# A change to a kernel

A Trainium2 kernel in raw Bass. Each change is traced through the code before it is run; then its result is given, and at the end why.

## The inputs

From the reference program:

~~~python
D_MODEL = 2048
BATCH = 1
SEQ = 256
DEPTH = 1
ATTN_WIDTH = D_MODEL // 2
HEAD_DIM = 64
N_Q_HEADS = ATTN_WIDTH // HEAD_DIM
N_KV_HEADS = 2
GROUP = N_Q_HEADS // N_KV_HEADS
KV_WIDTH = N_KV_HEADS * HEAD_DIM
WINDOW = 128
BLOCK = 128
RNN_WIDTH = D_MODEL - ATTN_WIDTH
RNN_HEAD_DIM = 128
N_RNN_HEADS = RNN_WIDTH // RNN_HEAD_DIM
CHUNK = 64
MIX_WIDTH = ATTN_WIDTH + RNN_WIDTH
D_FF = 4 * D_MODEL
IN_WIDTH = ATTN_WIDTH + 2 * KV_WIDTH + 4 * RNN_WIDTH
SPLITS = tuple(int(s) for s in np.cumsum([ATTN_WIDTH, KV_WIDTH, KV_WIDTH,
                                           RNN_WIDTH, RNN_WIDTH, RNN_WIDTH]))
EPS = 1e-6
DEPTH_2 = 2
MIX = D_MODEL
D_MLA = MIX // 2
D_CONV = MIX - D_MLA
N_HEADS = 8
NOPE_DIM = 128
ROPE_DIM = 64
V_DIM = D_MLA // N_HEADS
QK_DIM = NOPE_DIM + ROPE_DIM
Q_LORA = 512
KV_LORA = 256
ROPE_THETA = 10000.0
Q_BLOCK = 128
CONV_K = 31
IN_COLS = Q_LORA + KV_LORA + ROPE_DIM + D_MLA + 2 * D_CONV + D_CONV
_drawn_inputs = setup_inputs
def setup_inputs(seed=0):
    out = dict(first_inputs(seed))
    for name, value in second_inputs(seed + 1).items():
        if name != "x":
            out[name + "_2"] = value
    return out
def setup_inputs(seed=0):
    import zlib
    import numpy as np
    out = dict(_drawn_inputs(seed))
    spreads = {}
    factors = {'rnn_lb_logits': 8.0,
     'ada_b_2': 4.919,
     'norm_g_2': 3.803,
     'q_lat_g_2': 8.0,
     'kv_lat_g_2': 8.0,
     'q_norm_g_2': 8.0,
     'k_norm_g_2': 8.0,
     'glu_b_2': 8.0,
     'dw_b_2': 8.0,
     'conv_ln_g_2': 5.493,
     'conv_ln_b_2': 8.0,
     'b_pw_2': 8.0}
    for name, (base, spread) in spreads.items():
        noise = np.random.default_rng([zlib.crc32(name.encode()), seed]).standard_normal(out[name].shape)
        drawn = base * np.exp(spread * noise) if base else spread * noise
        out[name] = __import__('jax').numpy.asarray(drawn.astype(out[name].dtype))
    for name, factor in factors.items():
        out[name] = (out[name] * factor).astype(out[name].dtype)
    return out
~~~

## The kernel

This version passes the check below. Parts that the changes do not touch are left out, as marked.

~~~python
from contextlib import ExitStack
import numpy as np
import concourse.bass as bass
from concourse import mybir
F32 = mybir.dt.float32
F32R = mybir.dt.float32r
U32 = mybir.dt.uint32
I32 = mybir.dt.int32
ACT = mybir.ActivationFunctionType
ALU = mybir.AluOpType
AX = mybir.AxisListType
EPS = 1e-6
# ... lines 13 to 20 left out
def columns():
    at, out = 0, {}
# ... lines 23 to 38 left out
    return out, at
def constants():
    p = np.arange(128)
    q = np.arange(128)
    out = {}
    out["ident"] = np.eye(128)
    out["ones"] = np.ones((128, 128))
    out["half0"] = np.repeat((p < 64)[:, None], 32, 1) * 1.0
    rot = np.zeros((128, 128))
    for base in (0, 64):
        for i in range(32):
# ... lines 50 to 56 stand in the diff
    hotr[64:, 1] = 1.0
    out["hotr"] = hotr
    t = q[:, None]
    dist = np.concatenate([t - p[None, :], t + 128 - p[None, :], t - p[None, :]], 1).astype(np.float64)
    out["dist"] = np.where((dist >= 0) & (dist < 128), dist, -MASKED * 1e4)
    causal = np.concatenate([t - p[None, :], t + 128 - p[None, :], t - p[None, :]], 1)
# ... lines 63 to 66 left out
        tt = np.array([b * 2 * m + m + i for b in range(64 // m) for i in range(m)])[None, :]
# ... lines 68 to 70 left out
def constant_places():
    at, out = 0, {}
# ... lines 73 to 90 left out
        self.e, self.signals, self.passed = e, signals, {}
    def wait_ge(self, name, value):
        if self.passed.get(name, 0) < value:
            self.passed[name] = value
            self.e.wait_ge(self.signals[name], value)
class Course:
# ... lines 97 to 102 left out
    def small_bank(self):
        self.turn += 1
        if 4 + self.turn % 4 == self.held:
            self.turn += 1
        return 4 + self.turn % 4
# ... lines 108 to 153 left out
        self.pair, self.taken, self.before, self.done = pair, taken, before, first + count
        self.staggered, self.onto = staggered, onto
def weight_course(t):
# ... lines 157 to 177 left out
    def spread(n, *parts):
# ... lines 179 to 183 left out
        for q, c in enumerate(fresh):
            chunks.append(c)
            for _ in range((q + 1) * n // len(fresh) - q * n // len(fresh)):
                layer, third, k = adaptive.pop(0)
                at = 128 * (48 * layer + 16 * third + k)
# ... lines 189 to 211 left out
    group, first, stored, taken, before = {}, 0, 0, 0, {}
    for tensor, g, k0, k1, kts, w, pair in order:
# ... lines 214 to 220 left out
                mark = ("g_mul", 8 * int(tensor[7]) + 2 * g + 2)
# ... lines 222 to 237 left out
        before[pair] = mark
        group[(tensor, g) if k1 == kts else (tensor, g, "half")] = n
        first += count
    return chunks, group
SIGNALS = (
# ... lines 243 to 256 stand in the diff
    m = {}
    def sb(c, name, shape, dt=F32):
        m[name] = c.enter_context(nc.sbuf_tensor(name, shape, dt))
    sb(ctx, "X", [128, 2, 2048])
    sb(ctx, "HTh", [128, 16, 256], F32R)
# ... lines 262 to 271 left out
    sb(ctx, "HS", [128, 256])
# ... lines 273 to 281 left out
    sb(ctx, "MXB", [128, 256])
# ... lines 283 to 289 left out
        sb(c, "S", [128, 8, 384])
# ... lines 291 to 314 left out
        sb(c, "UV", [128, 8, 286])
        sb(c, "UG", [128, 8, 256])
# ... lines 317 to 329 left out
            sb(d, "R2", [128, 256])
# ... lines 331 to 342 left out
def views(m):
# ... lines 344 to 347 left out
    def cn(name):
        a, n = place[name]
        return m["CN"][:, a:a + n]
# ... lines 351 to 353 left out
def flat(v):
    return v.rearrange("p a b -> p (a b)")
# ... lines 356 to 360 left out
def tensor_program(e, m, signals, plan):
    chunks, group = plan
    pe = Queue(e, signals)
    pk, cn = views(m)
    ident, ones = cn("ident"), cn("ones")
    bank = [m[f"PS{i}"] for i in range(8)]
    free = {}
# ... lines 368 to 372 left out
    course = Course(chunks, split, adaptive)
    def small():
        b = course.small_bank()
        if b in free:
            pe.wait_ge(*free[b])
        return b
    def mm(b, c0, c1, lhs, rhs, st, sp, rows=slice(0, 128)):
        return e.matmul(bank[b][rows, c0:c1], lhs, rhs, start=st, stop=sp, skip_group_check=True)
# ... lines 381 to 389 left out
    def staggered(n, act_h, act_l, ready):
        if n.before:
            pe.wait_ge(*n.before)
        if n.pair >= 2 and not n.onto:
            for b in (2 * n.pair, 2 * n.pair + 1):
                pe.wait_ge(*free[b])
# ... lines 396 to 402 left out
        for j, nk in course.begin(n):
            pe.wait_ge("split", j + 1)
            for kk in range(nk):
                pe.wait_ge(*ready(2 * (j - n.first) + kk))
# ... lines 407 to 414 left out
    def products(n, act_h, act_l, ready, cols=None, rows=None):
        if n.before:
            pe.wait_ge(*n.before)
        if n.pair >= 2 and n.k0 == 0 and not n.onto:
            for b in (2 * n.pair, 2 * n.pair + 1):
                pe.wait_ge(*free[b])
        bk = [bank[2 * n.pair], bank[2 * n.pair + 1]]
        kt = n.k0
        for j, nk in course.begin(n):
            wh, wl, w = m[f"WH{j % NHL}"], m[f"WL{j % NHL}"], n.width
            pe.wait_ge("split", j + 1)
            for kk in range(nk):
                pe.wait_ge(*ready(kt))
# ... lines 428 to 434 left out
                    e.matmul(out, sh, al, start=False, stop=False, skip_group_check=True)
                    op = e.matmul(out, sl, ah, start=False, stop=final, skip_group_check=True)
                for tt in range(2) if rows else ():
                    op = row_products(bk, cols, rows, tt, ah, al, wh, wl, kk * w, first, final)
                kt += 1
# ... lines 440 to 445 stand in the diff
        for _ in range(n):
            mm(b, 0, 128, ident, ident, True, True)
    def tile_of(name, first=0):
        return lambda kt: m[name][:, first + kt, :]
    hidden = tile_of("HTh"), tile_of("HTl")
    def turn(q):
        for kt in range(16):
# ... lines 453 to 458 left out
            for tt in range(2):
                op = e.transpose(bank[b][:, 128 * tt:128 * tt + 128],
                                 m["X" if q == 1 else "Y"][:, tt, 128 * kt:128 * kt + 128], ident)
# ... lines 462 to 477 left out
    def attention():
        QA, KA, VA, S = m["QA"], m["KA"], m["VA"], m["S"]
        PT = Y[:, 0, 0:1536].rearrange("p (a b) -> p a b", a=4)
        for g in range(2):
            while ("query", g) not in flags:
                yield
            for n in range(26):
                if n < 8 and n % 2 == 0:
# ... lines 486 to 492 left out
                    for k, (lo, b) in enumerate(zip((0, 64), pair)):
                        mm(b, 128, 384, QA[lo:lo + 64, j, 128:256], KA[lo:lo + 64, :], False, True).then_inc(
                            signals["score"], 1)
                        free[b] = ("score_in", 8 * g + n + k + 1)
                if 15 <= n < 23:
                    h = PAIRS[n - 15]
                    b = small()
                    pe.wait_ge("probs", 4 * g + h // 2 + 1)
                    for c in range(3):
                        op = e.transpose(bank[b][:, 128 * c:128 * c + 128], S[:, h, 128 * c:128 * c + 128], ident)
                    op.then_inc(signals["pt_mm"], 1)
                    free[b] = ("pt", 8 * g + n - 14)
                if 18 <= n < 26 and n % 2 == 0:
                    b = small()
                    pe.wait_ge("pt", 8 * g + n - 16)
                    for c0, c1, v, first, final in ((0, 0, 0, True, True), (128, 128, 0, False, False),
                                                    (128, 256, 1, False, True)):
                        for k, lo in enumerate((0, 64)):
                            op = mm(b, c0, c0 + 128, VA[:, v, lo:lo + 64], PT[:, (n - 18 + k) % 4, c1:c1 + 128], first,
                                    final, slice(lo, lo + 64))
                    op.then_inc(signals["pv"], 1)
                    free[b] = ("oa", 4 * g + (n - 18) // 2 + 1)
                yield
        yield
# ... lines 517 to 525 stand in the diff
    def recurrence():
        KK = m["KK"]
        for hh in range(2):
            while ("proj", hh) not in flags:
                yield
            qr = flat(m["QR"][:, 4 * hh:4 * hh + 4, :])
            for n in range(20):
                if n == 4:
                    for half in range(2):
# ... lines 535 to 537 left out
                        for i in range(4):
                            a = 512 * half + 128 * i
                            op = mm(b, 128 * i, 128 * i + 128, KK[:, a:a + 128], qr[:, a:a + 128], i == 0, i == 3)
                        op.then_inc(signals["r_diag"], 1)
                        free[b] = ("r_att", 10 * hh + 2 + half)
# ... lines 543 to 561 left out
    def head_outputs():
        HS, SR = m["HS"], m["S"][:, :, 0:256]
        VR = Y[:, 1, :].rearrange("p (t d) -> p t d", t=2)
        for hh in range(2):
            AD = flat(m["FR"][:, 4 * hh:4 * hh + 4, :]).rearrange("p (g t) -> p g t", g=8)
            for n in range(7):
                for i in range(2 * n, 2 * n + 2) if n < 2 else ():
# ... lines 569 to 574 left out
                    mm(b, 0, 128, v0, AD[:, 2 * i, :], True, True)
                    mm(b, 128, 256, v0, m["AXX"][:, hh, i, :], False, False)
                    mm(b, 128, 256, v1, AD[:, 2 * i + 1, :], False, True).then_inc(signals["r_head"], 1)
                    free[b] = ("r_out", 4 * hh + i + 1)
                if n == 3:
                    b = small()
# ... lines 581 to 598 stand in the diff
                yield
    def attention_half():
        while side_a in course.strands or side_r in course.strands:
            yield
        yield
        yield
# ... lines 605 to 608 left out
    def key_latents(L):
        for n in range(6):
            if n == 1:
                b = small()
                pe.wait_ge("l_sq", 2 * L + 1)
                for i in range(2):
                    op = mm(b, 0, 256, ones, VT[:, i, :], i == 0, i == 1)
# ... lines 616 to 628 left out
    def heads(L):
        QP, KV, HS, SQR = m["QP"], m["KV"], m["HS"], m["SQR"]
        for u, rope, turns in ((2 * L, 1, 1), (2 * L + 1, 4, 5)):
            while u % 2 and ("queries", L) not in flags:
                yield
            for n in range(11):
# ... lines 635 to 642 left out
                if 1 <= n < 5:
                    pe.wait_ge("h_sq", 4 * u + n)
                    for k, h in enumerate((n - 1, n + 3)):
                        at, r = 32 * (h // 2), h % 2
# ... lines 647 to 650 left out
                for i in range(2 * n - 4, min(2 * n - 2, rope)) if n in (2, 3) else ():
                    r = small()
                    pe.wait_ge("h_gain", u + 1)
                    mm(r, 0, 256, cn("rot"), QP[:, i, :] if u % 2 else KV[:, 2, :], True, True).then_inc(
# ... lines 655 to 658 left out
                if n in (6, 8):
                    pair = [small(), small()]
                    pe.wait_ge("h_ms", u + 1)
                    for k in range(2):
                        for i, r in enumerate(pair, n - 6):
                            at = 32 * i
# ... lines 665 to 672 left out
    def attend(L):
# ... lines 674 to 677 left out
        for n in range(26):
            if n % 2 == 0 and n < 16:
# ... lines 680 to 688 left out
                mm(b, 128, 384, qp[:, 128:256], kp, False, True).then_inc(signals["a_score"], 1)
                free[b] = ("a_in", 8 * L + h + 1)
            if n % 2 == 0 and 6 <= n < 22:
# ... lines 692 to 694 left out
                for c in range(3):
                    op = e.transpose(bank[b][:, 128 * c:128 * c + 128], S2[:, h, 128 * c:128 * c + 128], ident)
                op.then_inc(signals["a_tp"], 1)
                free[b] = ("a_pt", 8 * L + h + 1)
            if n % 2 == 0 and 8 <= n < 24:
# ... lines 700 to 703 left out
                mm(b, 0, 128, v0, p[:, 0:128], True, True)
                mm(b, 128, 256, v0, p[:, 128:256], False, False)
                mm(b, 128, 256, v1, p[:, 256:384], False, True).then_inc(signals["a_pv"], 1)
                free[b] = ("a_out", 8 * L + h + 1)
            yield
    def channel_norm(L, taps):
# ... lines 710 to 730 stand in the diff
        for _ in range(10):
            yield
        b = small()
        pe.wait_ge("ada_col", 3 * L + 3)
        e.transpose(bank[b][0:16, 0:128], m["MODC"][:, L, 2, :], ident).then_inc(signals["g_mm"], 1)
        free[b] = ("g_col", L + 1)
# ... lines 737 to 775 left out
    for half in range(2):
        ready = lambda kt: ("up_l", 16 * half + kt // 2 + 1)
# ... lines 778 to 783 left out
    for L in range(2):
# ... lines 785 to 819 left out
        both = (lambda kt: m["OH"][:, kt, :] if kt < 8 else HTh[:, kt - 8, :],
                lambda kt: m["OL"][:, kt, :] if kt < 8 else HTl[:, kt - 8, :],
                lambda kt: ("o_l", 4 * L + kt // 2 + 1) if kt < 8 else ("p_l", 8 * L + kt // 2 + 1))
# ... lines 823 to 827 left out
def vector_program(e, m, signals, plan):
    chunks, group = plan
    dve = Queue(e, signals)
    pk, cn = views(m)
    ident = cn("ident")
    mask_words = cn("masks").bitcast(U32)
    bank = [m[f"PS{i}"] for i in range(8)]
    X, Y, ST, HTh, HTl, VT = m["X"], m["Y"], m["ST"], m["HTh"], m["HTl"], m["VT"]
    MODC, HS, MXB = m["MODC"], m["HS"], m["MXB"]
    col = columns()[0]
    def tt(name, out, a, b, op):
        return e.tensor_tensor(out, a, b, op).then_inc(signals[name], 1)
# ... lines 840 to 856 left out
    course = Course(chunks, split, adaptive)
    def small():
        return bank[course.small_bank()]
# ... lines 860 to 893 left out
    wide = []
    flags = set()
    def attention():
        S, MX, SM = m["S"], m["MX"], m["SM"]
        RB, OA = MXB, m["QA"]
        def pairs(v):
            return v.rearrange("p (k j) -> p k j", k=2)
        for g in range(2):
# ... lines 902 to 904 left out
            for n in range(26):
                if 1 <= n <= 8:
                    i = PAIRS[n - 1]
                    slope = float(np.exp2(np.float32(-8.0 * (4 * g + i % 4 + 8 * (i // 4) + 1) / 16)))
                    dve.wait_ge("cn", 16)
                    dve.wait_ge("score", 8 * g + n)
                    if g:
                        dve.wait_ge("pt_mm", n)
                    e.scalar_tensor_tensor(S[:, i, :], cn("dist"), -slope, pair[(n - 1) % 2][:, 0:384], ALU.mult,
                                           ALU.add).then_inc(signals["score_in"], 1)
                if n < 8 and n % 2 == 0:
                    pair = [small(), small()]
                if n == 8:
                    dve.wait_ge("score_in", 8 * g + 8)
                    if g:
                        dve.wait_ge("soft_add", 2)
                    e.tensor_reduce(MX[:, 0, :], S[:, :, PARTS[0]], AX.X, ALU.max).then_inc(signals["top"], 1)
                if n == 9:
                    e.tensor_reduce(MX[:, 1, :], S[:, :, PARTS[1]], AX.X, ALU.max).then_inc(signals["top"], 1)
                    dve.wait_ge("sink", 16)
                    for i in range(2):
                        dve.wait_ge("top", 4 * g + i + 1)
                        tt("top", pairs(MX[:, i, :]), pairs(MX[:, i, :]), sink, ALU.max)
                    dve.wait_ge("top", 4 * g + 4)
                    e.tensor_scalar(MX[:, 2:4, :], MX[:, 0:2, :], -1.0, None, ALU.mult).then_inc(
                        signals["top_neg"], 1)
                if n == 10:
                    dve.wait_ge("top_neg", g + 1)
                    for i in range(2):
                        tt("soft_sink", pairs(MX[:, i, :]), sink, pairs(MX[:, 2 + i, :]), ALU.add)
                if n == 14:
                    dve.wait_ge("soft_exp", g + 1)
                    tt("soft_add", SM[:, :, :], SM[:, :, :], MX[:, 0:2, :], ALU.add)
                    dve.wait_ge("soft_add", 2 * g + 1)
                    e.reciprocal(SM[:, :, :], SM[:, :, :]).then_inc(signals["soft_add"], 1)
                    dve.wait_ge("soft_add", 2 * g + 2)
                if n in (14, 15):
                    for h in (4 * (n - 14), 4 * (n - 14) + 2):
                        for i in range(2):
                            op = e.tensor_tensor(S[:, h:h + 2, PARTS[i]], S[:, h:h + 2, PARTS[i]],
                                                 SM[:, i, h:h + 2].rearrange("p (h o) -> p h o", o=1)
                                                 .broadcast_to([128, 2, PARTS[i].stop - PARTS[i].start]), ALU.mult)
                        op.then_inc(signals["probs"], 1)
                if 15 <= n < 23:
                    course.small_bank()
                if 18 <= n < 26 and n % 2 == 0:
                    course.small_bank()
                yield
# ... lines 953 to 958 stand in the diff
        dve.wait_ge("att_ms", 1)
        for i in range(8):
            e.scalar_tensor_tensor(OA[:, i, :], OA[:, i, :], pk("attn_gain")[:, i:i + 1], RB[:, :], ALU.mult,
                                   ALU.mult).then_inc(signals["att_out"], 1)
    def recurrence():
        RES, LB, KK, B, FC = m["RES"], m["LB"], m["KK"], m["B"], m["FC"]
# ... lines 965 to 989 left out
        for hh in range(2):
# ... lines 991 to 1069 left out
    def head_outputs():
        HS = m["HS"]
        GR = Y[:, 0, :].rearrange("p (h t) -> p h t", h=8)
        for hh in range(2):
            OR = m["FR"][:, 4 * hh:4 * hh + 4, :]
            for n in range(7):
                if n < 2:
                    course.small_bank()
                    course.small_bank()
                if n == 3:
# ... lines 1080 to 1094 stand in the diff
                yield
            OR = m["FR"][:, 4 * hh:4 * hh + 4, :]
            dve.wait_ge("r_unit", 2 * hh + 2)
            dve.wait_ge(*group["w_in", 9 + hh].taken)
            e.scalar_tensor_tensor(OR, OR, pk("rnn_gain"), GR[:, 4 * hh:4 * hh + 4, :], ALU.mult, ALU.mult).then_inc(
# ... lines 1100 to 1109 left out
    def rope_tables():
        COS, SIN, KQ = m["COS"], m["SIN"], MXB
# ... lines 1112 to 1118 left out
        e.tensor_copy(SIN[:, :], HS[:, :].bitcast(I32)).then_inc(signals["rope_v"], 1)
# ... lines 1120 to 1160 left out
    def convolution(L, c0):
        UV, UG = m["UV"], m["UG"]
# ... lines 1163 to 1172 left out
    def key_latents(L):
        KV, R2 = m["KV"], m["R2"]
# ... lines 1175 to 1190 left out
    def query_latents(L):
        QL, R2 = m["QN"][:, 0:4, :], m["R2"]
# ... lines 1193 to 1208 left out
    def heads(L):
        KV, HS, SQR, COS, SIN = m["KV"], m["HS"], m["SQR"], m["COS"], m["SIN"]
        for u, rope, turns in ((2 * L, 1, 1), (2 * L + 1, 4, 5)):
# ... lines 1212 to 1218 left out
            for n in range(11):
# ... lines 1220 to 1223 left out
                if n in (3, 4):
                    for i in range(2 * n - 6, min(2 * n - 4, rope)):
                        dve.wait_ge("rope_t", 2)
# ... lines 1227 to 1234 left out
                if n == 5:
# ... lines 1236 to 1240 left out
                    e.reciprocal(HS[:, :], HS[:, :]).then_inc(signals["h_ms"], 1)
                if n == 9:
                    wide = late
# ... lines 1244 to 1254 left out
                if n == 6:
                    wide = [small(), small()]
# ... lines 1257 to 1261 left out
    def attend(L):
# ... lines 1263 to 1266 left out
        for n in range(26):
            if n % 2 and n < 17:
                h = (n - 1) // 2
                dve.wait_ge("a_score", 8 * L + h + 1)
                e.scalar_tensor_tensor(S2[:, h, :], scores[:, 0:384], -1.0, cn("causal"), ALU.mult, ALU.add).then_inc(
# ... lines 1272 to 1276 left out
            if n % 2 == 0 and 4 <= n < 20:
                h = (n - 4) // 2
                dve.wait_ge("a_exp", 8 * L + h + 1)
                e.reciprocal(SM[:, :, h:h + 1], SM[:, :, h:h + 1]).then_inc(signals["a_add"], 1)
# ... lines 1281 to 1285 left out
            if n in (17, 18, 21, 25):
                pair = (17, 18, 21, 25).index(n)
                at = slice(2 * pair, 2 * pair + 2)
                dve.wait_ge("o_h", 4 * L + pair + 1)
                tt("o_l", m["OL"][:, at, :], MG[:, at, :], m["OH"][:, at, :].bitcast(F32), ALU.subtract)
            if n % 2 == 0 and n < 16:
                scores = small()
            if n % 2 == 0 and 6 <= n < 22:
                course.small_bank()
            if n % 2 == 0 and 8 <= n < 24:
                values = small()
            yield
    def channel_norm(L, taps):
# ... lines 1299 to 1321 stand in the diff
            yield
    def gate_rows(L):
        for _ in range(10):
            yield
        course.small_bank()
# ... lines 1327 to 1334 left out
    def sums(n, cg, i):
        cols = slice(512 * cg, 512 * cg + 512)
# ... lines 1337 to 1356 left out
    for c, name in enumerate(("x0", "x0b")):
        at = slice(1024 * c, 1024 * c + 1024)
# ... lines 1359 to 1419 left out
    for half in range(2):
        for g in range(8):
# ... lines 1422 to 1434 left out
            for i in range(2):
                at = slice(4 * g + 2 * i, 4 * g + 2 * i + 2)
# ... lines 1437 to 1465 left out
    for L in range(2):
# ... lines 1467 to 1481 left out
                op = e.scalar_tensor_tensor(m["UV"][:, c0 + f, 30:286],
                                            bank[2 * n.pair + f // 2][:, 256 * (f % 2):256 * (f % 2) + 256],
                                            pk(f"glu_b{L}")[:, c0 + f:c0 + f + 1], m["UG"][:, c0 + f, :], ALU.add,
                                            ALU.mult)
# ... lines 1486 to 1557 left out
def scalar_program(e, m, signals, plan, t):
    chunks, group = plan
    act = Queue(e, signals)
    pk, cn = views(m)
    bank = [m[f"PS{i}"] for i in range(8)]
    X, Y, ST, HTh, HTl, VT = m["X"], m["Y"], m["ST"], m["HTh"], m["HTl"], m["VT"]
    MODC, HS, MXB = m["MODC"], m["HS"], m["MXB"]
# ... lines 1565 to 1572 left out
    course = Course(chunks, split, adaptive)
    def small():
        return bank[course.small_bank()]
    rows = [0]
    EPS_COL, EPS_HEADS = ST[:, 61:62], ST[:, 60:61]
    def row_root(slot, width=1):
        rows[0] += 1
        act.wait_ge("mean", rows[0])
        e.activation(ST[:, slot:slot + width], ST[:, slot:slot + width], ACT.Sqrt, scale=1.0 / 2048.0,
                     bias=EPS_COL).then_inc(signals["root"], 1)
    def root_table():
        e.activation(ST[:, 63:64], ST[:, 62:63], ACT.Sqrt)
    def turn(q):
        L = q - 2
# ... lines 1587 to 1592 left out
        for kt in range(16):
            b = small()
            act.wait_ge("turned", 16 * q + kt + 1)
            if q < 2:
                e.activation(HTh[:, kt, :], b[:, 0:256], ACT.Copy, scale=gain[:, kt:kt + 1]).then_inc(
                    signals["ht_h"], 1)
            else:
                e.activation(HTh[:, kt, :], b[:, 0:256], ACT.Identity, scale=ST[:, kt:kt + 1],
                             bias=MODC[:, L, 0, kt:kt + 1])
                if kt >= 4:
                    act.wait_ge("ht_l", 16 * q + kt - 3)
                e.activation(VT[:, kt % 4, :], b[:, 0:256], ACT.Identity, scale=ST[:, kt:kt + 1],
                             bias=MODC[:, L, 0, kt:kt + 1]).then_inc(signals["ht_v"], 1)
# ... lines 1606 to 1614 left out
    def attention():
        S, MX, SM, OA = m["S"], m["MX"], m["SM"], m["QA"]
        PT = Y[:, 0, 0:1536].rearrange("p (a b) -> p a b", a=4)
        for g in range(2):
            while ("query", g) not in flags:
                yield
            for n in range(26):
# ... lines 1622 to 1624 left out
                for h in range(2 * (n - 10), 2 * (n - 10) + 2) if 10 <= n < 14 else ():
                    act.wait_ge("top_neg", g + 1)
# ... lines 1627 to 1629 left out
                if n == 13:
                    act.wait_ge("soft_sink", 2 * g + 2)
                    e.activation(MX[:, 0:2, :], MX[:, 0:2, :], ACT.Exp).then_inc(signals["soft_exp"], 1)
                if 19 <= n < 27 and n % 2:
                    j = 4 * g + (n - 19) // 2
                    act.wait_ge("pv", j + 1)
                    e.activation(OA[:, j, :], sums[:, 0:256], ACT.Copy).then_inc(signals["oa"], 1)
                if 16 <= n < 24:
                    k = n - 16
                    act.wait_ge("pt_mm", 8 * g + k + 1)
                    if 8 * g + k >= 4:
                        act.wait_ge("pv", 4 * g + k // 2 - 1)
                    e.activation(PT[:, k % 4, :], turned[:, 0:384], ACT.Copy).then_inc(signals["pt"], 1)
# ... lines 1643 to 1645 left out
                    sums = small()
                yield
        act.wait_ge("oa", 8)
        act.wait_ge("pt_mm", 16)
        e.activation(S[:, :, 0:256], OA[:, :, :], ACT.Square).then_inc(signals["att_sq"], 1)
        yield
# ... lines 1652 to 1658 stand in the diff
        LB, B, E0, FC = m["LB"], m["B"], m["E0"], m["FC"]
        act.wait_ge("lb", 1)
        e.activation(LB[:, 0, :], LB[:, 1, :], ACT.Sigmoid).then_inc(signals["lb_sig"], 1)
        def v4(ap):
            return ap.rearrange(V4, h=4, c=4)
        for hh in range(2):
            while ("proj", hh) not in flags:
                yield
            fr = flat(m["FR"][:, 4 * hh:4 * hh + 4, :])
            for n in range(20):
                if n == 0:
# ... lines 1670 to 1673 left out
                    for i in range(4):
                        hd = 4 * hh + i
                        op = e.activation(fr[:, 256 * i:256 * i + 256], fr[:, 256 * i:256 * i + 256], ACT.Identity,
                                          scale=LB[:, 1, hd:hd + 1], bias=LB[:, 0, hd:hd + 1])
# ... lines 1678 to 1702 left out
                if n == 6:
                    act.wait_ge("r_cross", hh + 1)
                    e.activation(m["AXX"][:, hh, :, :].rearrange("p h t -> p (h t)"), cross[:, :], ACT.Copy).then_inc(
# ... lines 1706 to 1714 left out
    def head_outputs():
        HS, SR = m["HS"], m["S"][:, :, 0:256]
        for hh in range(2):
            OR = m["FR"][:, 4 * hh:4 * hh + 4, :]
            for n in range(7):
                for i in range(2 * n - 2, 2 * n) if n in (1, 2) else ():
                    if i == 0:
                        act.wait_ge("att_ss", 1)
                    act.wait_ge("r_head", 4 * hh + i + 1)
                    e.activation(OR[:, i, :], heads_out[i % 2][:, 0:256], ACT.Copy).then_inc(signals["r_out"], 1)
                    act.wait_ge("r_out", 4 * hh + i + 1)
                    e.activation(SR[:, 4 * hh + i, :], OR[:, i, :], ACT.Square).then_inc(signals["r_sq"], 1)
                if n < 2:
                    heads_out = [small(), small()]
                if n == 3:
                    b = small()
# ... lines 1731 to 1737 stand in the diff
                    course.small_bank()
                yield
        for hh in range(2):
            while ("late", hh) not in flags:
                yield
    def attention_half():
# ... lines 1744 to 1747 left out
        e.dma_start(m["CB"][:, :], t["c"].broadcast_to([128, 2048])).then_inc(signals["c"], 16)
        for i in (0, 4):
            act.wait_ge("att_out", i + 4)
            e.activation(m["AH"][:, i:i + 4, :], m["QA"][:, i:i + 4, :], ACT.Copy).then_inc(signals["mix_h"], 1)
# ... lines 1752 to 1758 left out
    def rope_tables():
# ... lines 1760 to 1763 left out
        e.activation(m["SIN"][:, :], m["SIN"][:, :], ACT.Sin).then_inc(signals["rope_t"], 2)
    def convolution(L, c0):
        UV, UG = m["UV"], m["UG"]
        dw = pk(f"dw_w{L}").rearrange("p (c j) -> p c j", j=31)
        for turn_ in course.tap_steps(L, c0):
            for c in range(c0, c0 + 4) if turn_[0] == 0 else ():
                act.wait_ge(*group[f"w_in2_{L}", c0].taken)
                e.activation(UG[:, c, :], UV[:, c, 0:256], ACT.Identity, scale=dw[:, c, 0:1],
                             bias=pk(f"dw_b{L}")[:, c:c + 1]).then_inc(signals[f"taps{c0 // 4}"], 1)
            yield
    def key_latents(L):
        KV, R2 = m["KV"], m["R2"]
        for n in range(6):
# ... lines 1777 to 1781 left out
            if n == 2:
                act.wait_ge("l_ss", 2 * L + 1)
                act.wait_ge("g_out", 16 * L + 16)
                e.activation(R2[:, :], b[:, 0:256], ACT.Sqrt, scale=1.0 / 256.0, bias=EPS_COL).then_inc(
                    signals["l_root"], 1)
            if n == 4:
                act.wait_ge("l_mul", 2 * L + 1)
                e.activation(m["KVh"][:, :, :], KV[:, 0:2, :], ACT.Copy).then_inc(signals["l_h"], 1)
            yield
    def query_latents(L):
        QL, R2 = m["QN"][:, 0:4, :], m["R2"]
        for n in range(6):
# ... lines 1794 to 1799 left out
            if n == 2:
                act.wait_ge("l_ss", 2 * L + 2)
                act.wait_ge("l_mul", 2 * L + 1)
                e.activation(R2[:, :], b[:, 0:256], ACT.Sqrt, scale=1.0 / 512.0, bias=EPS_COL).then_inc(
                    signals["l_root"], 1)
            if n == 4:
                act.wait_ge("l_mul", 2 * L + 2)
                e.activation(m["QLh"][:, :, :], QL, ACT.Copy).then_inc(signals["l_h"], 1)
            yield
    def heads(L):
        QP, KV, HS, SQR = m["QP"], m["KV"], m["HS"], m["SQR"]
        for u, rope in ((2 * L, 1), (2 * L + 1, 4)):
            while u % 2 and ("queries", L) not in flags:
                yield
            for n in range(11):
# ... lines 1815 to 1828 left out
                if n == 1:
                    at = course.small_bank()
# ... lines 1831 to 1833 left out
                if n == 5:
# ... lines 1835 to 1837 left out
                    act.wait_ge("r_wide", 4)
                    e.activation(HS[:, :], bank[at][:, 0:256], ACT.Sqrt, scale=1.0 if u % 2 else 1.0 / 192.0,
                                 bias=EPS_HEADS if u % 2 else EPS_COL).then_inc(signals["h_root"], 1)
# ... lines 1841 to 1846 left out
    def attend(L):
# ... lines 1848 to 1852 left out
        for n in range(26):
            if n % 2 and 7 <= n < 23:
# ... lines 1855 to 1858 left out
                e.activation(PT[:, h % 2, :], turned[:, 0:384], ACT.Copy).then_inc(signals["a_pt"], 1)
# ... lines 1860 to 1865 left out
            if n % 2 and 3 <= n < 19:
                h = (n - 3) // 2
                act.wait_ge("a_top", 16 * L + 2 * h + 2)
                for i in range(2):
                    op = e.activation(S2[:, h, PARTS[i]], S2[:, h, PARTS[i]], ACT.Exp, scale=-1.0,
                                      bias=MX[:, i, h:h + 1], accum_out=SM[:, i, h:h + 1])
                op.then_inc(signals["a_exp"], 1)
            if n in (16, 17, 20, 24):
                pair = (16, 17, 20, 24).index(n)
                at = slice(2 * pair, 2 * pair + 2)
                act.wait_ge("a_score", 8 * L + 8)
                act.wait_ge("a_out", 8 * L + 2 * pair + 2)
                e.activation(m["OH"][:, at, :], MG[:, at, :], ACT.Copy).then_inc(signals["o_h"], 1)
            if n % 2 == 0 and n < 16:
                course.small_bank()
            if n % 2 == 0 and 6 <= n < 22:
                turned = small()
            if n % 2 == 0 and 8 <= n < 24:
                course.small_bank()
            yield
    def channel_norm(L, taps):
# ... lines 1887 to 1907 stand in the diff
                                      bias=pk(f"ln_b{L}")[:, i:i + 1])
                op.then_inc(signals["n_silu"], 1)
                act.wait_ge("n_silu", 4 * L + f // 2 + 1)
                act.wait_ge("half_done", group[f"w_in2_{L}", 9].done)
                e.activation(HTh[:, 8 + f:10 + f, :], UG[:, f:f + 2, :], ACT.Copy).then_inc(signals["p_h"], 1)
            yield
    def gate_rows(L):
# ... lines 1915 to 1918 left out
        act.wait_ge("g_mm", L + 1)
        e.activation(m["R2"][0:16, 0:128], b[0:16, 0:128], ACT.Copy).then_inc(signals["g_col"], 1)
        act.wait_ge("g_col", L + 1)
        e.dma_start(t["gate"][16 * L:16 * L + 16, :], m["R2"][0:16, 0:128]).then_inc(signals["g_out"], 16)
        yield
    def store_T(n, dst, func=ACT.Copy, scale=1.0):
# ... lines 1925 to 1934 left out
    def store_biased(n, dst, func, bias):
        act.wait_ge("half_done", n.done)
        for f in range(4):
            op = e.activation(dst(f), bank[2 * n.pair + f // 2][:, 256 * (f % 2):256 * (f % 2) + 256], func,
                              bias=bias[:, f:f + 1])
# ... lines 1940 to 1945 left out
    def row_square(r, i, c):
        at = slice(512 * c, 512 * c + 512)
# ... lines 1948 to 1952 left out
    e.dma_start(m["CN"][:, 0:128], t["cn"][:, 0:128]).then_inc(signals["id"], 16)
# ... lines 1954 to 1956 left out
    for c, name in enumerate(("x1", "x1b")):
        at = slice(1024 * c, 1024 * c + 1024)
        act.wait_ge(name, 16)
        e.activation(Y[:, 1, at], X[:, 1, at], ACT.Square, accum_out=ST[:, 46 + c:47 + c]).then_inc(signals["x_sq"], 1)
# ... lines 1961 to 1966 left out
    e.dma_start(m["SINK"][:, :], t["sinks"].broadcast_to([128, 16])).then_inc(signals["sink"], 16)
    QA, KA, VA, FR, QR = m["QA"], m["KA"], m["VA"], m["FR"], m["QR"]
# ... lines 1969 to 1974 left out
    e.activation(VA[:, :, :], bank[2 * n.pair + 1][:, 0:256].rearrange("p (t d) -> p t d", t=2), ACT.Copy).then_inc(
# ... lines 1976 to 2035 left out
    for half in range(2):
        for g in range(8):
# ... lines 2038 to 2041 left out
            for i in range(2):
                at = slice(4 * g + 2 * i, 4 * g + 2 * i + 2)
# ... lines 2044 to 2090 left out
    for L in range(2):
# ... lines 2092 to 2097 left out
        UV, UG, QN, QP, KN, KV, V2 = (m[k] for k in ("UV", "UG", "QN", "QP", "KN", "KV", "V2"))
# ... lines 2099 to 2199 left out
        signals = {name: ctx.enter_context(nc.semaphore(name)) for name in SIGNALS}
# ... lines 2201 to 2229 left out
def kernel(**inputs):
# ... lines 2231 to 2262 left out
    def put(name, v):
        at, n = col[name]
# ... lines 2265 to 2304 left out
~~~

## The check

Each version is built for the chip and then run in the instruction-level simulator with its race detector on. The run must end, and the outputs must be finite and agree with the reference within bounds. A version can fail by a data race, a semaphore race, a deadlock, NaN or inf, wrong values, a read of memory that it has not written, or a refusal by the build. The simulator fills memory that was never written with NaN and refuses most reads of bytes that still belong to an earlier tile.

## Change 1, to the kernel above

~~~diff
--- before.py
+++ after.py
@@ -50,7 +50,6 @@
             rot[base + 32 + i, base + i] = -1.0
             rot[base + i, base + 32 + i] = 1.0
     out["rot"] = rot
-    out["hot"] = np.repeat(np.arange(15)[None, :] == 7, 128, 0) * 1.0
     out["hot2"] = np.repeat(np.arange(33)[None, :] == 1, 128, 0) * 1.0
     hotr = np.zeros((128, 32))
     hotr[:64, 0] = 1.0
@@ -243,14 +242,14 @@
     "raw0 raw1 raw2 raw3 x0 x0b x1 x1b pk id cn c sink gain pos out "
     "high split half_done stored taken ada ada_col c_act "
     "warm mean root rstd xs turned ht_v ht_h ht_l x_sq x_up x_wide x_row mix_h mix_l tile0 y_sum y_sq y_gain "
-    "score score_in top top_neg soft_exp soft_sink soft_add probs pt_mm pt pv oa att_sq att_ss att_ms att_root att_out "
+    "score score_in top top_neg soft_exp soft_sink soft_add probs pt_mm pt pv oa att_sq att_part att_ss att_ms att_root att_out "
     "ones_row lb lb_sig r_sig r_f r_log r_key r_cum r_last r_att r_diag r_gap r_exp0 r_edge r_cross r_ax "
     "r_diff r_exp r_pair r_level r_head r_out r_sq r_ss r_ms r_root r_wide r_unit r_done "
     "rope_v rope_t up_relu up_sq up_h up_l "
     "gc uz taps0 taps1 l_sq l_ss l_rms l_root l_mul l_h l_l "
     "q_rope_sq h_sq h_sum h_rope_sum h_ms h_root h_gain h_rot h_sin h_rope h_wide h_apply "
     "a_score a_in a_top a_exp a_add a_probs a_tp a_pt a_pv a_out o_h o_l "
-    "n_sum n_mean n_sub n_sq n_ss n_ms n_root n_scale n_silu p_h p_l pw g_mm g_col g_out g_row g_mul x2"
+    "n_sum n_part n_mean n_sub n_sq n_ss n_ms n_root n_scale n_silu p_h p_l pw g_mm g_col g_out g_row g_mul x2"
 ).split()
 def tiles(nc, ctx):
     ncol, nconst = columns()[1], constant_places()[1]
@@ -440,6 +439,13 @@
             op.then_inc(signals["half_done"], 1)
         if n.pair >= 2:
             free[2 * n.pair] = free[2 * n.pair + 1] = n.taken
+    def spread_sum(b, of, ready=None):
+        for i in range(8):
+            if ready:
+                pe.wait_ge(*ready(i))
+            at = 32 * (i % 4)
+            op = mm(b, 0, 256, ones[:, 0:32], of(i), i < 4, i >= 4, slice(at, at + 32))
+        return op
     def keep_warm(n):
         b = 4 + (course.turn + 1) % 4
         pe.wait_ge(*free[b])
@@ -517,9 +523,13 @@
         b = small()
         pe.wait_ge("cn", 16)
         pe.wait_ge("att_sq", 1)
-        for i in range(8):
-            op = mm(b, 0, 256, ones, S[:, i, 0:256], i == 0, i == 7)
-        op.then_inc(signals["att_ss"], 1)
+        spread_sum(b, lambda i: S[:, i, 0:256]).then_inc(signals["att_ss"], 1)
+        free[b] = ("att_part", 1)
+        yield
+        yield
+        b = small()
+        pe.wait_ge("att_part", 1)
+        mm(b, 0, 256, ones, m["MXB"][:, :], True, True).then_inc(signals["att_ss"], 1)
         free[b] = ("att_root", 1)
         yield
         yield
@@ -581,18 +591,21 @@
                     pe.wait_ge("cn", 16)
                     pe.wait_ge("r_sq", 4 * hh + 4)
                     for i in range(4):
-                        op = mm(b, 0, 256, cn("hot")[:, 7 - i:11 - i], SR[:, 4 * hh + i, :], i == 0, i == 3,
-                                slice(0, 4))
+                        op = mm(b, 0, 256, cn("hot2")[:, 1:33], SR[:, 4 * hh + i, :], True, True,
+                                slice(32 * i, 32 * i + 32))
                     op.then_inc(signals["r_ss"], 1)
                     free[b] = ("r_root", hh + 1)
-                for i in range(0, 4, 2) if n == 5 else ():
-                    b = small()
+                if n == 5:
+                    pair = [small(), small()]
                     pe.wait_ge("r_ms", hh + 1)
                     for k in range(2):
-                        op = mm(b, 256 * k, 256 * k + 256, ident[0:4, i + k:i + k + 1].broadcast_to([4, 128]),
-                                HS[0:4, :], k == 0, k == 1)
-                    op.then_inc(signals["r_wide"], 1)
-                    free[b] = ("r_unit", 2 * hh + i // 2 + 1)
+                        for i, b in enumerate(pair):
+                            at = 32 * (2 * k + i)
+                            op = mm(b, 256 * k, 256 * k + 256, ident[at:at + 32, at:at + 1].broadcast_to([32, 128]),
+                                    HS[at:at + 32, :], k == 0, k == 1)
+                            if k:
+                                op.then_inc(signals["r_wide"], 1)
+                                free[b] = ("r_unit", 2 * hh + i + 1)
                 yield
         for hh in range(2):
             while ("late", hh) not in flags:
@@ -710,21 +723,27 @@
         UG, UV = m["UG"], m["UV"]
         while any(strand in course.strands for strand in taps):
             yield
-        for n in range(13):
+        for n in range(15):
             if n == 0:
                 b = small()
                 pe.wait_ge("taps0", 124 * L + 124)
                 pe.wait_ge("taps1", 124 * L + 124)
-                for i in range(8):
-                    op = mm(b, 0, 256, ones, UG[:, i, :], i == 0, i == 7)
-                op.then_inc(signals["n_sum"], 1)
+                spread_sum(b, lambda i: UG[:, i, :]).then_inc(signals["n_sum"], 1)
+                free[b] = ("n_part", 2 * L + 1)
+            if n == 2:
+                b = small()
+                pe.wait_ge("n_part", 2 * L + 1)
+                mm(b, 0, 256, ones, m["R2"][:, :], True, True).then_inc(signals["n_sum"], 1)
                 free[b] = ("n_mean", L + 1)
-            if n == 5:
+            if n == 6:
                 b = small()
-                for i in range(8):
-                    pe.wait_ge("n_sq", 4 * L + i // 2 + 1)
-                    op = mm(b, 0, 256, ones, UV[:, i, 0:256], i == 0, i == 7)
-                op.then_inc(signals["n_ss"], 1)
+                spread_sum(b, lambda i: UV[:, i, 0:256], lambda i: ("n_sq", 4 * L + i // 2 + 1)).then_inc(
+                    signals["n_ss"], 1)
+                free[b] = ("n_part", 2 * L + 2)
+            if n == 8:
+                b = small()
+                pe.wait_ge("n_part", 2 * L + 2)
+                mm(b, 0, 256, ones, m["MXB"][:, :], True, True).then_inc(signals["n_ss"], 1)
                 free[b] = ("n_root", L + 1)
             yield
     def gate_rows(L):
@@ -953,6 +972,9 @@
         yield
         course.small_bank()
         yield
+        yield
+        course.small_bank()
+        yield
         dve.wait_ge("att_root", 1)
         e.reciprocal(RB[:, :], RB[:, :]).then_inc(signals["att_ms"], 1)
         yield
@@ -1080,15 +1102,15 @@
                     course.small_bank()
                 if n == 4:
                     dve.wait_ge("r_root", hh + 1)
-                    e.reciprocal(HS[0:4, :], HS[0:4, :]).then_inc(signals["r_ms"], 1)
+                    e.reciprocal(HS[:, :], HS[:, :]).then_inc(signals["r_ms"], 1)
                 if n == 5:
                     wide = [small(), small()]
                 if n == 6:
                     for i in range(2):
                         dve.wait_ge("r_wide", 2 * hh + i + 1)
                         dve.wait_ge("r_out", 4 * hh + 4)
-                        tt("r_unit", flat(OR[:, 2 * i:2 * i + 2, :]), flat(OR[:, 2 * i:2 * i + 2, :]), wide[i][:, :],
-                           ALU.mult)
+                        tt("r_unit", OR[:, i:4:2, :], OR[:, i:4:2, :],
+                           wide[i][:, :].rearrange("p (k t) -> p k t", k=2), ALU.mult)
                 yield
         for hh in range(2):
             while ("late", hh) not in flags:
@@ -1299,23 +1321,23 @@
         UG, MU, RV = m["UG"], m["R2"], MXB
         while any(strand in course.strands for strand in taps):
             yield
-        for n in range(13):
-            if n in (0, 5):
+        for n in range(15):
+            if n in (0, 2, 6, 8):
                 b = small()
-            if n == 2:
-                dve.wait_ge("n_sum", L + 1)
-                e.tensor_scalar(MU[:, :], b[:, 0:256], 1.0 / 1024, None, ALU.mult).then_inc(signals["n_mean"], 1)
+            if n == 3:
+                dve.wait_ge("n_sum", 2 * L + 2)
+                e.tensor_scalar(MU[:, :], b[:, 0:256], 1.0 / (32 * 1024), None, ALU.mult).then_inc(signals["n_mean"], 1)
                 dve.wait_ge("n_mean", L + 1)
-            for f in range(4 * n - 8, 4 * n - 4, 2) if n in (2, 3) else ():
+            for f in range(4 * n - 12, 4 * n - 8, 2) if n in (3, 4) else ():
                 tt("n_sub", UG[:, f:f + 2, :], UG[:, f:f + 2, :], bc_tok(MU[:, :], 2), ALU.subtract)
-            if n == 7:
+            if n == 9:
                 dve.wait_ge("n_root", L + 1)
                 e.reciprocal(RV[:, :], RV[:, :]).then_inc(signals["n_ms"], 1)
                 dve.wait_ge("n_ms", L + 1)
-            for f in range(4 * n - 28, 4 * n - 24, 2) if n in (7, 8) else ():
+            for f in range(4 * n - 36, 4 * n - 32, 2) if n in (9, 10) else ():
                 tt("n_scale", UG[:, f:f + 2, :], UG[:, f:f + 2, :], bc_tok(RV[:, :], 2), ALU.mult)
-            if n >= 9:
-                f = 2 * n - 18
+            if n >= 11:
+                f = 2 * n - 22
                 dve.wait_ge("p_h", 8 * L + f // 2 + 1)
                 tt("p_l", HTl[:, 8 + f:10 + f, :], UG[:, f:f + 2, :], HTh[:, 8 + f:10 + f, :].bitcast(F32),
                    ALU.subtract)
@@ -1652,7 +1674,12 @@
         b = small()
         yield
         act.wait_ge("att_ss", 1)
-        e.activation(MXB[:, :], b[:, 0:256], ACT.Sqrt, scale=1.0 / 1024.0, bias=EPS_COL).then_inc(
+        e.activation(MXB[:, :], b[:, 0:256], ACT.Copy).then_inc(signals["att_part"], 1)
+        yield
+        b = small()
+        yield
+        act.wait_ge("att_ss", 2)
+        e.activation(MXB[:, :], b[:, 0:256], ACT.Sqrt, scale=1.0 / (32 * 1024.0), bias=EPS_COL).then_inc(
             signals["att_root"], 1)
         yield
     def recurrence():
@@ -1731,7 +1758,7 @@
                 if n == 4:
                     act.wait_ge("r_ss", hh + 1)
                     act.wait_ge("r_wide", 2 * hh)
-                    e.activation(HS[0:4, :], b[0:4, 0:256], ACT.Sqrt, scale=1.0 / 128.0, bias=EPS_COL[0:4, :]).then_inc(
+                    e.activation(HS[:, :], b[:, 0:256], ACT.Sqrt, scale=1.0 / 128.0, bias=EPS_COL).then_inc(
                         signals["r_root"], 1)
                 if n == 5:
                     course.small_bank()
@@ -1887,21 +1914,26 @@
         UG, UV = m["UG"], m["UV"]
         while any(strand in course.strands for strand in taps):
             yield
-        for n in range(13):
-            if n == 0:
-                course.small_bank()
-            if n == 5:
+        for n in range(15):
+            if n == 1:
+                act.wait_ge("n_sum", 2 * L + 1)
+                act.wait_ge("l_h", 2 * L + 2)
+                e.activation(m["R2"][:, :], b[:, 0:256], ACT.Copy).then_inc(signals["n_part"], 1)
+            if n == 7:
+                act.wait_ge("n_ss", 2 * L + 1)
+                act.wait_ge("n_scale", 4 * L)
+                act.wait_ge("rope_t", 2)
+                e.activation(MXB[:, :], b[:, 0:256], ACT.Copy).then_inc(signals["n_part"], 1)
+            if n in (0, 2, 6, 8):
                 b = small()
-            for f in range(4 * n - 12, 4 * n - 8, 2) if n in (3, 4) else ():
+            for f in range(4 * n - 16, 4 * n - 12, 2) if n in (4, 5) else ():
                 act.wait_ge("n_sub", 4 * L + f // 2 + 1)
                 e.activation(UV[:, f:f + 2, 0:256], UG[:, f:f + 2, :], ACT.Square).then_inc(signals["n_sq"], 1)
-            if n == 7:
-                act.wait_ge("n_ss", L + 1)
-                act.wait_ge("n_scale", 4 * L)
-                act.wait_ge("rope_t", 2)
-                e.activation(MXB[:, :], b[:, 0:256], ACT.Sqrt, scale=1.0 / 1024.0, bias=EPS_COL).then_inc(
+            if n == 9:
+                act.wait_ge("n_ss", 2 * L + 2)
+                e.activation(MXB[:, :], b[:, 0:256], ACT.Sqrt, scale=1.0 / (32 * 1024.0), bias=EPS_COL).then_inc(
                     signals["n_root"], 1)
-            for f in range(4 * n - 32, 4 * n - 28, 2) if n in (8, 9) else ():
+            for f in range(4 * n - 40, 4 * n - 36, 2) if n in (10, 11) else ():
                 act.wait_ge("n_scale", 4 * L + f // 2 + 1)
                 for i in (f, f + 1):
                     op = e.activation(UG[:, i, :], UG[:, i, :], ACT.Silu, scale=pk(f"ln_g{L}")[:, i:i + 1],
~~~

### Trace

1. Hunks in order.
 - Constant `hot` is dropped; `hot2` (33 columns, a one in column 1) stays.
 - `SIGNALS` gains `att_part` and `n_part`.
 - New `spread_sum`: eight matmuls into four 32-partition strips of one bank.
 - Tensor attention: strip sums, then a second matmul over `MXB`. `att_ss` now reaches 2.
 - Tensor `head_outputs`: sums land at partition 32i, and the broadcast uses K=32 slices into `pair`.
 - Tensor `channel_norm`: 15 steps, banks at n = 0, 2, 6, 8.
 - Vector: one more bank turn in attention, a full-height `HS` reciprocal, `r_unit` on `OR[:, i:4:2, :]`, and shifted norm steps.
 - Scalar: copies to `MXB` and `R2`, new scales, a full-height `HS` root, and shifted norm steps.

2. `hot` and the new names. The printed user `cn("hot")[:, 7 - i:11 - i]` is replaced. `hot2[:, 1:33]` has 32 columns with the one at index 0, so it is in range. Any other uses of `hot` would stand in left-out lines, and the body of `constant_places` is left out. Both new semaphores are in the list from which `signals` is built.

3. `spread_sum` arithmetic. For i=0, `at`=0, start is true, stop is false, and the output is rows 0:32. For i=3, `at`=96 with start. For i=4, `at`=0 without start, which accumulates onto i=0. For i=7, `at`=96, the last. Does the start at i=1 wipe strip 0? The PSUM page of the Trainium skill confines the clearing to the written quadrants of the bank, so strip 0 keeps its bits. All eight have K=128, so they differ in column tile only, and the skill allows that in one bank. Each strip holds two terms repeated on 32 partitions; the full `ones` product therefore gives 32 times the total. The scales `1.0 / (32 * 1024.0)` and `1.0 / (32 * 1024)` cancel that. The increment sits on the eighth matmul, and matmuls complete in program order.

4. Bank turns in attention. After the last n=25 step the strands go A to F.
 - Tensor: A yields, B takes a bank, C yields, D takes a bank, E yields.
 - Scalar: A squares, B takes a bank, C copies, D takes a bank, E does the root.
 - Vector: A yields, B turns, C is the added `yield`, D turns, E does the reciprocal.
 The turns agree at B and D.

5. `MXB` in attention. The copy follows `att_ss` 1 and increments `att_part`. PE waits for `att_part` 1, reads `MXB` and raises `att_ss` to 2. The root overwrites `MXB` only after `act.wait_ge("att_ss", 2)`. The first bank is released on `("att_part", 1)`, the second on `("att_root", 1)`. In `head_outputs`, `act.wait_ge("att_ss", 1)` protects `S` against overwriting; all reads of `S` precede that first increment. The second matmul reads `MXB` only, so the old constant is still right.

6. `channel_norm` counts. With L=0, `n_sum` goes 1 (strips), 2 (total); with L=1, 3 and 4. ACT waits for 2L+1 and the vector engine for 2L+2. `n_part` goes 1 and 2, then 3 and 4, and PE waits for the same numbers. `n_ss` follows the same pattern at n=7 and n=9. Vector subtraction: n=3 gives f=0,2 and n=4 gives 4,6. Scalar squares: n=4 gives 0,2 and n=5 gives 4,6. Scaling is at n=9 and 10, Silu at n=10 and 11, and `p_l` at n=11..14 with f=0,2,4,6. The bank taken at n=0 is read at n=1, n=2 at n=3, n=6 at n=7 and n=8 at n=9, each before `b` is rebound. The counts close.

7. `R2` and `MXB` in the norm. Does the copy to `R2` meet the latents' use of it? `act.wait_ge("l_h", 2 * L + 2)` follows ACT's own wait for `l_mul` 2L+2, the query scaling. The vector write of `MU` comes after `n_sum` 2L+2, when PE has read `R2`. `MXB` is guarded by `n_scale` 4L and `rope_t` 2. Whether the query strand always precedes this one on ACT rests on left-out lines; the count itself is reachable.

8. `head_outputs` sums. Four matmuls with K=128 write rows 32i to 32i+32, each with start in its own quadrant. Partition 32i holds the sum, the other 31 hold zero. The root over all 128 partitions gives about 1e-3 there and the reciprocal about 1000, finite. All bytes of `HS` that are read are written by that root. `act.wait_ge("r_wide", 2 * hh)` still orders the second half, since k=1 increments twice per half.

9. The broadcast. `pair` is banks A and B. The loop issues:
 - k=0, i=0: rows 0:32, bank A, columns 0:256, start.
 - k=0, i=1: rows 32:64, bank B, columns 0:256, start.
 - k=1, i=0: rows 64:96, bank A, columns 256:512.
 - k=1, i=1: rows 96:128, bank B, columns 256:512.
 The values are right: `ident[at:at+32, at:at+1]` selects partition `at`, bank i holds heads i and i+2, and `OR[:, i:4:2, :]` matches them. The k=0 start leaves the bits of columns 256:512 clear, so k=1 overwrites.

10. Is anything between the first and third matmul, both into bank A? They use row tiles 0 and 64 of the array and all 128 output partitions. The only wait, `pe.wait_ge("r_ms", hh + 1)`, stands before all four. The TensorE page says matmuls in distinct row groups run concurrently, with starts about 4 ns apart. The PSUM page says different row tiles may not access one bank at the same time, that software must synchronise them, and that a collision was measured. Disjoint columns do not help, because the rule is by bank and quadrant. Bank B has the same fault with row tiles 32 and 96. The old form read `HS[0:4, :]` for all four, one row tile. In `heads`, `at = 32 * i` is tied to the bank `r`, so each bank sees one row tile there, and the attention scores give `lo` 0 and 64 a bank each. Here the bank is shared between row tiles with nothing ordering the two writes.

11. Consumers. `r_unit` i=0 waits for `r_wide` 2hh+1, which follows the third matmul, so its read of bank A is after both writes; B is a different bank. This closes, and so does `free[b]` with `r_unit` 2hh+i+1.

12. Weighing. Counts, bank turns, scales and buffer guards hold in the printed lines. The one fault found is the pair of K=32 matmuls from different row tiles into one bank, issued in both halves with no wait between. It is a PSUM bank conflict rather than an arithmetic error; the values alone would come out right if the writes ran in sequence. Whether the check models row tiles is the main doubt. The forecast is a bank conflict in the `r_wide` matmuls.

Verdict before the run: it fails with a data race (chance of passing: 42 in 100).

### Result

The version failed with a data race.

~~~text
PsumBankConflict: PSUM bank conflict (core 0): PE WRITE(PS4) and the earlier PE WRITE(PS4) both use PSUM bank 4, partitions 0-31, and nothing orders them: the earlier instruction is PE instruction #1954 and engine PE is only synchronized with PE instructions through #1905. PSUM collision: two Tensor Engine matmuls from different row tiles (stationary operands at SBUF partitions 0 and 64, tiling mode 32x128) write the same PSUM bank quadrant (partitions 0-127 and 0-127) without ordering. The PE array runs different row tiles of one tiling mode concurrently; on trn2 this is NRT error 1004 (PSUM_COLLISION) at 4 or more fp32 columns per matmul and silently wrong sums at 1-2 columns.
Prior Instruction I-2205 :  PE Matmult wait:S[r_ms]>=1 out=[dt.float32@PS4_set:[[512, 128], [1, 256]]] in=[dt.float32@HS_set:[[256, 32], [1, 256]], dt.float32@CN_set:[[1697, 32], [0, 128]]] start_tensor_calc=True stop_tensor_calc=False tile_size=(32, 128) tile_position=(0, 0) 
Current Instruction I-2207 :  PE Matmult out=[dt.float32@PS4_set+256:[[512, 128], [1, 256]]] in=[dt.float32@HS_set+16384:[[256, 32], [1, 256]], dt.float32@CN_set+108672:[[1697, 32], [0, 128]]] start_tensor_calc=False stop_tensor_calc=True tile_size=(32, 128) tile_position=(64, 0)  update:S[r_wide]++1
~~~

## Trying a fix

Step 10 found this: I-2205, `tile_position=(0, 0)`, and I-2207, `(64, 0)`, are the first and third broadcast matmuls, both into PS4. The line `at = 32 * (2 * k + i)` ties the row tile to the head. A repair can tie it to the bank `i`, as K=64 slices do.

~~~diff
--- before.py
+++ after.py
@@ -592,6 +592,7 @@
                     pe.wait_ge("r_sq", 4 * hh + 4)
                     for i in range(4):
+                        at = 64 * (i % 2) + 32 * (i // 2)
                         op = mm(b, 0, 256, cn("hot2")[:, 1:33], SR[:, 4 * hh + i, :], True, True,
-                                slice(32 * i, 32 * i + 32))
+                                slice(at, at + 32))
                     op.then_inc(signals["r_ss"], 1)
                     free[b] = ("r_root", hh + 1)
@@ -601,7 +602,7 @@
                     for k in range(2):
                         for i, b in enumerate(pair):
-                            at = 32 * (2 * k + i)
-                            op = mm(b, 256 * k, 256 * k + 256, ident[at:at + 32, at:at + 1].broadcast_to([32, 128]),
-                                    HS[at:at + 32, :], k == 0, k == 1)
+                            at, one = 64 * i, 64 * i + 32 * k
+                            op = mm(b, 256 * k, 256 * k + 256, ident[at:at + 64, one:one + 1].broadcast_to([64, 128]),
+                                    HS[at:at + 64, :], k == 0, k == 1)
                             if k:
                                 op.then_inc(signals["r_wide"], 1)
~~~

Bank `i` now sees row tile `64 * i` only, so queue order serves its two writes. Head h is summed at partition 64(h % 2) + 32(h // 2), which the selector picks, and `OR[:, i:4:2, :]` still matches. All four quadrants stay written, and no count or bank turn moves. The new risk is small, since the scores already use K=64 slices. A second fault in `channel_norm`, such as the new `R2` copy behind `l_h`, could have been hidden. Chance of passing: 80 in 100.

The patched version passed the check.

The pass confirms that tying the row tile to the bank clears the reported conflict; the patched version was not run on a chip. The patch cures the fault and adds no wait. It keeps the four strip sums and the full-height `HS`, but gives up the four K=32 row tiles for two of K=64. The same loop also mends the pair with `i` = 1, which no run reported or tested alone.

## Why change 1 failed

The rule that decides the case is in the message and in the Trainium skill's PSUM page: different row tiles may not write one bank quadrant at once, and software must synchronize them. Disjoint columns do not exempt them. Before the change all four matmuls read `HS[0:4, :]`, so they shared one row tile and queue order was enough. The hazard is real on a chip: at 256 columns the skill and the message give error 1004.

The trace in hindsight. The real cause was reached. Step 10 decided it, with row tiles 0 and 64 found in one bank and no wait between; step 9's hand expansion of the four matmuls supplied the numbers. One word of step 10 is wrong: it calls `r_ms` the only wait, while the two `small()` calls can wait on `free[b]` as well. These too stand before all four matmuls, so its conclusion stands. The result settles step 12's doubt whether the check models row tiles: it does. Steps 2 and 7 rested partly on left-out lines, any other uses of `hot` and the strand order on ACT; the patched version keeps both changes and passes the check.

To carry over. When matmuls contract over slices of fewer than 128 partitions, list row tile against PSUM bank and quadrant for every matmul. Two row tiles of one tiling mode in one bank quadrant need ordering between them, even on disjoint columns.
